# A change to a kernel

A Trainium2 kernel in Tile. Each change is traced through the code before it is run; then its result is given, and at the end why.

## The inputs

From the reference program:

~~~python
D_MODEL = 1024
BATCH = 1
SEQ = 1024
DEPTH = 1
PLE_DIM = 256
N_HEADS = 8
N_KV = 2
HPG = N_HEADS // N_KV
HEAD_DIM = 64
ROT_DIM = HEAD_DIM // 4
ROPE_THETA = 500000.0
CMP_BLOCK = 32
CMP_STRIDE = 16
CMP_HIDDEN = 128
SEL_BLOCK = 64
SEL_TOPK = 16
WINDOW = 512
Q_BLOCK = 128
CONV_CH = 512
CONV_WIDTH = 31
FFN_DIM = 2816
FFN_CONV_WIDTH = 3
EPS = 1e-6
NEG = -1e30
FORCED_SCORE = 1e6
ATT_W = N_HEADS * HEAD_DIM
KV_W = N_KV * HEAD_DIM
IN_COLS = ATT_W + 6 * KV_W + 3 * N_HEADS + 2 * CONV_CH + 2 * D_MODEL
kernel_name = "hybrid_nsa_conformer_convffn_block"
_first_inputs = setup_inputs
_narrow_inputs = setup_inputs
~~~

The reference program's inputs, by name, type and shape:

~~~text
x: float32 [1, 1024, 1024]
p: float32 [1, 1, 1024, 256]
positions: int32 [1, 1024]
norm_mix_g: float32 [1, 1024]
w_in: float32 [1, 1024, 4376]
pe_k: float32 [1, 32, 64]
pe_v: float32 [1, 32, 64]
cmp_k_w1: float32 [1, 2048, 128]
cmp_k_w2: float32 [1, 128, 64]
cmp_v_w1: float32 [1, 2048, 128]
cmp_v_w2: float32 [1, 128, 64]
conv_dw_w: float32 [1, 31, 1, 512]
conv_dw_b: float32 [1, 512]
conv_ln_g: float32 [1, 512]
conv_ln_b: float32 [1, 512]
w_a: float32 [1, 512, 1024]
w_b: float32 [1, 512, 1024]
w_o: float32 [1, 1024, 1024]
norm_ffn_g: float32 [1, 1024]
w_up: float32 [1, 1024, 5632]
ffn_dw_w: float32 [1, 3, 1, 5632]
ffn_dw_b: float32 [1, 5632]
w_down: float32 [1, 2816, 1024]
norm_ple_g: float32 [1, 1024]
w_ple_gate: float32 [1, 1024, 1024]
w_ple_proj: float32 [1, 256, 1024]
norm_final_g: float32 [1024]
~~~

## The kernel

This version passes the check below. Parts that the changes do not touch are left out, as marked.

~~~python
from contextlib import ExitStack
import numpy as np
import concourse.bass as bass
import concourse.tile as tile
from concourse import mybir
from concourse._compat import with_exitstack
F32 = mybir.dt.float32
F32R = mybir.dt.float32r
BF16 = mybir.dt.bfloat16
I32 = mybir.dt.int32
AF = mybir.ActivationFunctionType
OP = mybir.AluOpType
AX = mybir.AxisListType
P = 128
T = 1024
D = 1024
KD = D // P
NCH = T // P
FFN = 2816
NF = FFN // P
CONV_CH = 512
CONV_W = 31
NEG = -1e30
EPS = 1e-6
N_CMP = 63
FG = 2
C_Q, C_KC, C_VC, C_SEL, C_WIN, C_GLU, C_GA, C_GB = 0, 512, 640, 768, 1024, 1304, 2328, 3352
O_GMIX, O_GFFN, O_GPLE, O_GFIN = 0, 8, 16, 24
O_CW = 32
O_CB = O_CW + 4 * CONV_W
O_LG = O_CB + 4
# ... lines 32 to 36 left out
N_PAR = O_PEV + 16
# ... lines 38 to 41 left out
PI_1 = 6.28125
PI_2 = 2029.0 / 2.0 ** 20
PI_3 = TWO_PI - PI_1 - PI_2
@with_exitstack
def block_kernel(ctx, tc, xT, pT, pos, par_d, w_in, ck1, ck2, cv1, cv2, w_a, w_b, w_o, w_up, w_down,
                 w_pg, w_pp, outT):
# ... lines 48 to 54 stand in the diff
        return sb.tile(shape, dt, name=f"{tag}_{count[0]}", tag=tag, bufs=BUFS.get(tag, 1))
    PB = {}
    psum = [None, None]
    def psum_banks(**banks):
        if psum[0] is not None:
            psum[0].__exit__(None, None, None)
        psum[0] = tc.tile_pool(name="ps", bufs=1, space=bass.MemoryType.PSUM, reuse_waits="tile")
        psum[1] = psum[0].__enter__()
        PB.clear()
        PB.update(banks)
    def ps(tag, shape):
        count[0] += 1
        return psum[1].tile(shape, F32, name=f"ps{tag}_{count[0]}", tag="ps" + tag, bufs=PB[tag])
    psum_banks(A=2, PT=2, O=1, F=1)
    def f(ap):
        return ap.bitcast(F32)
    def split_w(raw, shape, hi_tag="wh", lo_tag="wl"):
        hi = t(hi_tag, shape, F32R)
        lo = t(lo_tag, shape, F32R)
        nc.scalar.activation(hi, raw, AF.Copy)
        nc.gpsimd.tensor_tensor(lo, raw, f(hi), op=OP.subtract)
        return hi, lo
    def load_w(src, shape, hi_tag="wh", lo_tag="wl", raw_tag="raw"):
        raw = t(raw_tag, shape)
        nc.sync.dma_start(raw, src)
        return split_w(raw, shape, hi_tag, lo_tag)
    def mm3(out, lh, ll, rh, rl, start, stop):
        nc.tensor.matmul(out, lh, rh, start=start, stop=False)
        nc.tensor.matmul(out, lh, rl, start=False, stop=False)
        nc.tensor.matmul(out, ll, rh, start=False, stop=stop)
    def wcols(w, c0, n, k0=0, k1=KD):
        return w[k0 * P:k1 * P, c0:c0 + n].rearrange("(k p) c -> p k c", p=P)
    par = sb.tile([P, N_PAR], F32, name="par")
    nc.sync.dma_start(par, par_d)
    ident = sb.tile([P, P], F32, name="ident")
    nc.gpsimd.memset(ident, 0.0)
    nc.gpsimd.affine_select(out=ident, in_=ident, pattern=[[-1, P]], compare_op=OP.not_equal, fill=1.0,
                            base=0, channel_multiplier=1)
    ones = sb.tile([P, 1], F32, name="ones")
    nc.vector.memset(ones, 1.0)
    Rs = sb.tile([P, T], F32, name="Rs")
    rT = sb.tile([P, NCH], F32, name="rT")
# ... lines 97 to 106 stand in the diff
            pr = ps("PT", [P, 512])
            for c in range(4):
# ... lines 109 to 150 stand in the diff
    nc.gpsimd.affine_select(out=valid, in_=valid, pattern=[[0, 1]], compare_op=OP.is_ge, fill=0.0,
                            base=-31, channel_multiplier=1)
    NP = NCH + 1
    posi = sb.tile([P, NP], I32, name="posi")
    nc.vector.memset(posi, 0)
    nc.sync.dma_start(posi[:, 0:NCH], bass.AP(tensor=pos.tensor, offset=pos.offset, ap=[[1, P], [P, NCH]]))
    nc.sync.dma_start(posi[0:N_CMP, NCH:NP],
# ... lines 158 to 164 stand in the diff
    cosT = sb.tile([P, NP, 8], F32, name="cosT")
    sinT = sb.tile([P, NP, 8], F32, name="sinT")
    ang = tg[:, 16:16 + NP * 8].rearrange("p (c i) -> p c i", i=8)
    kk = tg[:, 128:128 + NP * 8].rearrange("p (c i) -> p c i", i=8)
    nc.vector.tensor_tensor(ang, posf[:, :, None].to_broadcast([P, NP, 8]),
                            inv[:, None, :].to_broadcast([P, NP, 8]), op=OP.mult)
    nc.vector.tensor_scalar(kk, ang, 1.0 / TWO_PI, MAGIC, op0=OP.mult, op1=OP.add)
    nc.vector.tensor_scalar(kk, kk, -MAGIC, None, op0=OP.add)
    for cst in (PI_1, PI_2, PI_3):
        nc.vector.scalar_tensor_tensor(ang, kk, -cst, ang, op0=OP.mult, op1=OP.add)
    PIF = 3.1415925
    nc.vector.tensor_scalar(ang, ang, PIF, -PIF, op0=OP.min, op1=OP.max)
    nc.scalar.activation(sinT, ang, AF.Sin)
    nc.vector.tensor_scalar(ang, ang, TWO_PI / 4, None, op0=OP.add)
    nc.vector.tensor_scalar(kk, ang, PIF, -TWO_PI, op0=OP.is_gt, op1=OP.mult)
    nc.vector.tensor_tensor(ang, ang, kk, op=OP.add)
    nc.vector.tensor_scalar(ang, ang, PIF, -PIF, op0=OP.min, op1=OP.max)
# ... lines 182 to 188 stand in the diff
            if len(shape) == 4:
                return a.rearrange("p (a b c) -> p a b c", b=shape[2], c=shape[3])
            if len(shape) == 3:
                return a.rearrange("p (a b) -> p a b", b=shape[2])
            return a
        tm = [vw(a) for a in tm]
        lo = (slice(None),) * (len(shape) - 1) + (slice(0, 8),)
        hi = (slice(None),) * (len(shape) - 1) + (slice(8, 16),)
        x1, x2 = v[lo], v[hi]
        e = nc.vector
        e.tensor_tensor(tm[0], x1, cos, op=OP.mult)
        e.tensor_tensor(tm[1], x2, sin, op=OP.mult)
        e.tensor_tensor(tm[2], x2, cos, op=OP.mult)
        e.tensor_tensor(tm[3], x1, sin, op=OP.mult)
        e.tensor_tensor(x1, tm[0], tm[1], op=OP.subtract)
        e.tensor_tensor(x2, tm[2], tm[3], op=OP.add)
    def z_tile(wh, wl, o=0):
        pz = ps("A", [P, T])
        for k in range(KD):
            for hf in range(2):
                s = slice(hf * 512, (hf + 1) * 512)
                mm3(pz[:, s], wh[:, k, o:o + P], wl[:, k, o:o + P], uh[k][:, s], ul[k][:, s],
                    k == 0, k == KD - 1)
        return pz
    pending = []
# ... lines 214 to 222 stand in the diff
        a = acc[j]
        w = cw[:, j, tap:tap + 1]
        if s == 0:
            nc.vector.tensor_scalar(a, y, w, par[:, O_CB + j:O_CB + j + 1], op0=OP.mult, op1=OP.add)
        else:
            nc.vector.scalar_tensor_tensor(a[:, s:], y[:, :T - s], w, a[:, s:], op0=OP.mult, op1=OP.add)
    def start_conv(j, y):
        acc[j] = t("H", [P, T])
        conv_tap(j, y, CONV_W - 1)
    for j in range(4):
        wa = w_first if j == 0 else load_w(wcols(w_in, C_GLU + j * P, P), [P, KD, P])
# ... lines 234 to 251 stand in the diff
        st = []
        def one(c):
            n = nt[c // 2][:, c % 2, :]
            pt = ps("PT", [P, CONV_CH])
            for j in range(4):
                cc = hf * 4 + c
                nc.tensor.transpose(pt[:, j * P:(j + 1) * P], acc[j][:, cc * P:(cc + 1) * P], ident)
            nc.scalar.activation(n, pt, AF.Copy)
# ... lines 260 to 263 left out
            rs = t("lrs", [P, 1])
            nc.vector.tensor_scalar(rs, mv[:, 1:2], EPS, None, op0=OP.add)
            nc.gpsimd.tensor_tensor(rs, rs, mhalf[:, 0:1], op=OP.pow)
            nc.vector.tensor_scalar(n, n, mv[:, 0:1], rs, op0=OP.subtract, op1=OP.mult)
        def back(j):
# ... lines 269 to 278 stand in the diff
        for c in range(4):
            pending.append(lambda c=c: one(c))
        for j in range(4):
            pending.append(lambda j=j: back(j))
    ln_half(0)
    ln_half(1)
    ga_d = dr.tile([D, T], F32, name="ga_d")
    gb_d = dr.tile([D, T], F32, name="gb_d")
    for j in range(KD):
        pz = z_tile(*load_w(wcols(w_in, C_GA + j * P, P), [P, KD, P]))
        g_t = t("Q", [P, T])
# ... lines 290 to 296 stand in the diff
        pz = z_tile(*load_w(wcols(w_in, col0, P), [P, KD, P]))
        zr = t("Q", [P, T])
        nc.vector.tensor_tensor(zr, pz, Rs, op=OP.mult)
        zv = zr.rearrange("p (m two) -> p two m", two=2)
        x32 = t("Q", [P, 2, 512])
        for pr in range(2):
            for g in range(2):
                nc.scalar.activation(x32[pr * 64:(pr + 1) * 64, g, :], zv[g * 64:(g + 1) * 64, pr, :], AF.Copy)
        xh, xl = split_w(x32, [P, 2, 512], "M", "M")
        w1v = w1.rearrange("(j p) h -> p j h", p=P)
        kt = t("K", [P, 1024])
        pacc = kt[:, 0:128]
        h1 = kt[:, 128:254].rearrange("p (n g) -> p n g", g=2)
        s = kt[:, 256:382].rearrange("p (n g) -> p n g", g=2)
        w2t = kt[:, 384:448]
        kv = kt[0:64, 512:640].rearrange("p (g d) -> p g d", d=64)
        kd = kt[0:64, 640:896].rearrange("p (g a d) -> p g a d", a=2, d=64)
        phid = ps("O", [P, N_CMP, 2])
# ... lines 315 to 320 stand in the diff
                if jj == 0:
# ... lines 322 to 328 stand in the diff
                    return x[:, :, jj:jj + 8 * (N_CMP - 1) + 1:8].rearrange("p g n -> p n g")
                mm3(phid, hi[:, j, :], lo[:, j, :], mv(xh), mv(xl), jj == 0, jj == 15)
        pbias = ps("F", [P, 1])
        nc.tensor.matmul(pbias, pacc, ones, start=True, stop=True)
        bias = t("cbias", [P, 1])
        nc.vector.tensor_copy(bias, pbias)
        nc.scalar.activation(h1, phid, AF.Identity, bias=bias)
        nc.vector.tensor_tensor(s, h1, h1, op=OP.mult)
        nc.vector.tensor_scalar(s, s, 0.044715, 1.0, op0=OP.mult, op1=OP.add)
        nc.vector.tensor_tensor(s, s, h1, op=OP.mult)
        nc.scalar.activation(s, s, AF.Tanh, scale=float(np.sqrt(2.0 / np.pi)))
        nc.vector.scalar_tensor_tensor(h1, s, 1.0, h1, op0=OP.add, op1=OP.mult)
        nc.sync.dma_start(w2t, w2)
        po = ps("F", [64, 2, 64])
# ... lines 343 to 345 left out
        nc.scalar.activation(kv[0:N_CMP], po[0:N_CMP], AF.Copy, scale=0.5)
        if is_k:
            rope(kv[:, :, 0:16], cosT[0:64, NCH:NP, :].to_broadcast([64, 2, 8]),
                 sinT[0:64, NCH:NP, :].to_broadcast([64, 2, 8]), [64, 2, 8])
            pk = ps("F", [P, 2, 64])
            nc.vector.tensor_copy(kd, kv[:, :, None, :].to_broadcast([64, 2, 2, 64]))
            for g in range(2):
                nc.tensor.transpose(pk[:, g, :], kd[:, g].rearrange("p a d -> p (a d)"), ident[0:64, 0:64])
            nc.scalar.activation(kcmp, pk, AF.Copy)
            nc.vector.tensor_tensor(kcmp[64:P], pk[64:P], f(kcmp[64:P]), op=OP.subtract)
        else:
# ... lines 357 to 365 stand in the diff
        for c in range(NCH):
            pz = ps("F" if c % 2 else "O", [P, n])
            for k in range(KD):
                wh, wl = hs[k // 4]
# ... lines 370 to 376 stand in the diff
        for g in range(2):
            kst[br, g] = t("K", [P, T], F32R)
        def evac(c, pz):
            z = zt[c // 4]
            nc.scalar.activation(z[:, c % 4, :], pz[:, 0:256], AF.Copy, scale=rT[:, c:c + 1])
            if n > 256:
                nc.scalar.activation(gates[:, c, :], pz[:, 256:n], AF.Tanh, scale=rTh[:, c:c + 1])
# ... lines 384 to 386 left out
            kview = z[:, :, 0:P].rearrange("p c (g d) -> p c g d", d=64)[:, :, :, 0:16]
            cs = slice(h4 * 4, h4 * 4 + 4)
            rope(kview, cosT[:, cs, None, :].to_broadcast([P, 4, 2, 8]),
                 sinT[:, cs, None, :].to_broadcast([P, 4, 2, 8]), [P, 4, 2, 8])
            vst[br, h4] = v = t("V", [P, 4, 2, P], F32R)
# ... lines 392 to 404 stand in the diff
        token_cols(c0, n, tags, evac)
    kv_branch("win", C_WIN, 280, ("wh", "wl"))
    kv_branch("sel", C_SEL, 256, ("Q", "PT"))
    nc.vector.tensor_scalar(gates, gates, 0.5, 0.5, op0=OP.mult, op1=OP.add)
    q_d = dr.tile([2, T, 256], F32, name="q_d")
    for g in range(2):
        def evac_q(c, pz, g=g):
            z = t("M", [P, 4, 64])
            nc.scalar.activation(z, pz, AF.Copy, scale=rTs[:, c:c + 1])
            rope(z[:, :, 0:16], cosT[:, c, None, :].to_broadcast([P, 4, 8]),
                 sinT[:, c, None, :].to_broadcast([P, 4, 8]), [P, 4, 8])
# ... lines 416 to 549 stand in the diff
    for j in range(4):
        cr = t("M", [P, T])
        nc.sync.dma_start(cr, c_d[j * P:(j + 1) * P, :])
        hi, lo = t("U", [P, T], F32R), t("U", [P, T], F32R)
        nc.scalar.activation(hi, cr, AF.Copy, scale=0.5)
        nc.vector.scalar_tensor_tensor(lo, cr, 0.5, f(hi), op0=OP.mult, op1=OP.subtract)
        ch.append(hi)
        cl.append(lo)
    def half_k(wd, j, xh, xl, w):
        pz = ps("A", [P, T])
        o = (j % 2) * P
        for k in range(4):
            for hf in range(2):
                s = slice(hf * 512, (hf + 1) * 512)
                mm3(pz[:, s], w[0][:, k, o:o + P], w[1][:, k, o:o + P], xh[k][:, s], xl[k][:, s], k == 0, k == 3)
        return pz
    for j in range(KD):
        if j % 2 == 0:
            w = load_w(wcols(w_b, j * P, 256, 0, 4), [P, 4, 256])
        pz = half_k(w_b, j, ch, cl, w)
        g_t = t("M", [P, T])
        nc.sync.dma_start(g_t, gb_d[j * P:(j + 1) * P, :])
        b = t("U", [P, T])
        nc.vector.scalar_tensor_tensor(b, g_t, 1.0, pz, op0=OP.add, op1=OP.mult)
        tb.append(b)
    oh, ol = [], []
    for k in range(4):
        hi, lo = t("K", [P, T], F32R), t("V", [P, T], F32R)
        nc.scalar.activation(hi, oT[k], AF.Copy)
# ... lines 579 to 585 stand in the diff
            w = load_w(wcols(w_a, j * P, 256, 0, 4), [P, 4, 256])
        pz = half_k(w_a, j, oh, ol, w)
        g_t = t("M", [P, T])
        nc.sync.dma_start(g_t, ga_d[j * P:(j + 1) * P, :])
        nc.vector.scalar_tensor_tensor(g_t, g_t, 1.0, pz, op0=OP.add, op1=OP.mult)
        nc.gpsimd.tensor_tensor(g_t, g_t, tb[j], op=OP.add)
        hi, lo = t(mtags[2 * j], [P, T], F32R), t(mtags[2 * j + 1], [P, T], F32R)
        nc.scalar.activation(hi, g_t, AF.Copy, scale=0.5)
        nc.vector.scalar_tensor_tensor(lo, g_t, 0.5, f(hi), op0=OP.mult, op1=OP.subtract)
        mh.append(hi)
        ml.append(lo)
# ... lines 597 to 603 stand in the diff
        nc.sync.dma_start(ht, xT[j * P:(j + 1) * P, :])
        pz = ps("A", [P, T])
        for k in range(KD):
            for hf in range(2):
                s = slice(hf * 512, (hf + 1) * 512)
                mm3(pz[:, s], w[0][:, k, :], w[1][:, k, :], mh[k][:, s], ml[k][:, s], k == 0, k == KD - 1)
# ... lines 610 to 616 stand in the diff
    def up_tile(cc):
        w = load_w(wcols(w_up, cc * P, P), [P, KD, P])
        pz = ps("A", [P, T])
        for k in range(KD):
            for hf in range(2):
                s = slice(hf * 512, (hf + 1) * 512)
                mm3(pz[:, s], w[0][:, k, :], w[1][:, k, :], vh[k][:, s], vl[k][:, s], k == 0, k == KD - 1)
        zr = t("U", [P, T])
        nc.vector.tensor_tensor(zr, pz, Rs, op=OP.mult)
        a = t("U", [P, T])
        fw = par[:, O_FW + 3 * cc:O_FW + 3 * cc + 3]
        nc.scalar.activation(a, zr, AF.Identity, scale=fw[:, 2:3], bias=par[:, O_FB + cc:O_FB + cc + 1])
# ... lines 629 to 642 stand in the diff
    def down_group(cs, fs):
        ws = [load_w(w_down[c * P:(c + 1) * P, :], [P, D], "Q", "PT") for c in cs]
        for j in range(KD):
            for hf in range(2):
                s = slice(hf * 512, (hf + 1) * 512)
                pd = ps("O" if hf else "PT", [P, 512])
                for i in range(len(cs)):
                    js = slice(j * P, (j + 1) * P)
                    mm3(pd, ws[i][0][:, js], ws[i][1][:, js], fs[i][0][:, s], fs[i][1][:, s], i == 0,
                        i == len(cs) - 1)
                nc.vector.tensor_tensor(h[j][:, s], h[j][:, s], pd, op=OP.add)
# ... lines 654 to 660 stand in the diff
    down_group(*prev)
    ph, pl = [], []
# ... lines 663 to 680 stand in the diff
        w = load_w(wcols(w_pg, j * P, P), [P, KD, P])
        pz = ps("A", [P, T])
        for k in range(KD):
            for hf in range(2):
                s = slice(hf * 512, (hf + 1) * 512)
                mm3(pz[:, s], w[0][:, k, :], w[1][:, k, :], vh[k][:, s], vl[k][:, s], k == 0, k == KD - 1)
        g_t = t("U", [P, T])
        nc.vector.tensor_tensor(g_t, pz, Rs, op=OP.mult)
        nc.scalar.activation(g_t, g_t, AF.Tanh, scale=0.5)
        for hf in range(2):
            s = slice(hf * 512, (hf + 1) * 512)
            pp = ps("O" if hf else "PT", [P, 512])
            o = (j % 4) * P
            for k in range(2):
# ... lines 695 to 706 stand in the diff
        nc.vector.scalar_tensor_tensor(h[j], h[j], par[:, O_GFIN + j:O_GFIN + j + 1], Rs, op0=OP.mult,
                                       op1=OP.mult)
        nc.sync.dma_start(outT[j * P:(j + 1) * P, :], h[j])
def kernel(x, p, positions, norm_mix_g, w_in, pe_k, pe_v, cmp_k_w1, cmp_k_w2, cmp_v_w1, cmp_v_w2, conv_dw_w,
           conv_dw_b, conv_ln_g, conv_ln_b, w_a, w_b, w_o, norm_ffn_g, w_up, ffn_dw_w, ffn_dw_b, w_down,
# ... lines 712 to 714 left out
    def cols(v):
# ... lines 716 to 719 left out
    packed = np.concatenate([
        cols(norm_mix_g[0]), cols(norm_ffn_g[0]), cols(norm_ple_g[0]), cols(norm_final_g),
        taps(conv_dw_w[0], CONV_W), cols(conv_dw_b[0]), cols(conv_ln_g[0]), cols(conv_ln_b[0]),
        taps(ffn_dw_w[0], 3), cols(ffn_dw_b[0]), cols(pe_k[0]), cols(pe_v[0])], axis=1)
    ins = [("xT", np.asarray(x)[0].T), ("pT", np.asarray(p)[0, 0].T), ("pos", np.asarray(positions)[0]),
           ("par", packed), ("w_in", w_in[0]), ("ck1", cmp_k_w1[0]), ("ck2", cmp_k_w2[0]),
# ... lines 726 to 729 left out
    for name, a in ins:
        a = np.ascontiguousarray(a)
        arrays[f"in_{name}"] = a
        args.append(nc.dram_tensor(f"in_{name}", a.shape, mybir.dt.from_np(a.dtype), kind="ExternalInput").ap())
    args.append(nc.dram_tensor("outT", (D, T), F32, kind="ExternalOutput").ap())
# ... lines 735 to 738 left out
~~~

## The check

Each version is built for the chip and then run in the instruction-level simulator with its race detector on. The run must end, and the outputs must be finite and agree with the reference within bounds. A version can fail by a data race, a semaphore race, a deadlock, NaN or inf, wrong values, a read of memory that it has not written, or a refusal by the build. The simulator fills memory that was never written with NaN and refuses most reads of bytes that still belong to an earlier tile. Tile gives a tile its slot at its first write; tiles of one tag take their slots in the order in which the code first writes them, while other ready work may be reordered; a deadlock over slots is found when the kernel is built.

## Change 1, to the kernel above

~~~diff
--- before.py
+++ after.py
@@ -48,7 +48,7 @@
     nc = tc.nc
     sb = ctx.enter_context(tc.tile_pool(name="sb", bufs=1))
     dr = ctx.enter_context(tc.tile_pool(name="dr", bufs=1, space=bass.MemoryType.DRAM))
-    BUFS = {"U": 16, "K": 4, "V": 4, "P": 6, "Q": 2, "PT": 2, "H": 4, "M": 4, "raw": 2, "wh": 2, "wl": 2}
+    BUFS = {"sums": 3, "nm": 4, "rr": 3, "U": 16, "K": 4, "V": 4, "PS": 4, "PW": 4, "Q": 2, "PT": 2, "H": 4, "M": 4, "raw": 2, "wh": 2, "wl": 2}
     count = [0]
     def t(tag, shape, dt=F32):
         count[0] += 1
@@ -97,10 +97,11 @@
     rTs = sb.tile([P, NCH], F32, name="rTs")
     mhalf = sb.tile([P, NCH], F32, name="mhalf")
     nc.vector.memset(mhalf, -0.5)
+    HALF = [slice(0, 512), slice(512, 1024)]
     def rstd(sq):
         pt = ps("F", [P, NCH])
         for c in range(NCH):
-            nc.tensor.matmul(pt[:, c:c + 1], sq[:, c * P:(c + 1) * P], ones, start=True, stop=True)
+            nc.tensor.matmul(pt[:, c:c + 1], sq[c // 4][:, (c % 4) * P:(c % 4 + 1) * P], ones, start=True, stop=True)
         nc.vector.tensor_scalar(rT, pt, 1.0 / D, EPS, op0=OP.mult, op1=OP.add)
         nc.gpsimd.tensor_tensor(rT, rT, mhalf, op=OP.pow)
         for hf in range(2):
@@ -109,42 +110,51 @@
                 cc = hf * 4 + c
                 nc.tensor.matmul(pr[:, c * P:(c + 1) * P], rT[:, cc:cc + 1].to_broadcast([P, P]), ident,
                                  start=True, stop=True)
-            nc.scalar.activation(Rs[:, hf * 512:(hf + 1) * 512], pr, AF.Copy)
-    def stream_in(j, src, goff, uh, ul, sq, tag="U"):
+            nc.scalar.activation(Rs[:, HALF[hf]], pr, AF.Copy)
+    def split_gain(j, src, goff, uh, ul):
         g = par[:, goff + j:goff + j + 1]
         nc.scalar.activation(uh, src, AF.Copy, scale=g)
         nc.vector.scalar_tensor_tensor(ul, src, g, f(uh), op0=OP.mult, op1=OP.subtract)
-        if j == 0:
-            nc.scalar.activation(sq, src, AF.Square)
-        else:
-            s = t(tag, [P, T])
-            nc.scalar.activation(s, src, AF.Square)
-            nc.gpsimd.tensor_tensor(sq, sq, s, op=OP.add)
+    def new_sq():
+        return [t("PW", [P, 512]) for _ in range(2)]
+    def add_sq(j, src, sq, eng):
+        for hf in range(2):
+            if j == 0:
+                nc.scalar.activation(sq[hf], src[:, HALF[hf]], AF.Square)
+            else:
+                s = t("PW", [P, 512])
+                nc.scalar.activation(s, src[:, HALF[hf]], AF.Square)
+                eng.tensor_tensor(sq[hf], sq[hf], s, op=OP.add)
     uh = [t("U", [P, T], F32R) for _ in range(KD)]
     ul = [t("U", [P, T], F32R) for _ in range(KD)]
-    sq = t("PT", [P, T])
+    sq = new_sq()
+    xts = []
     w_first = load_w(wcols(w_in, C_GLU, P), [P, KD, P])
     for k in range(KD):
         xt = t("H" if k < 4 else "M", [P, T])
         nc.sync.dma_start(xt, xT[k * P:(k + 1) * P, :])
-        stream_in(k, xt, O_GMIX, uh[k], ul[k], sq, "PT")
+        split_gain(k, xt, O_GMIX, uh[k], ul[k])
+        xts.append(xt)
+    for k in range(KD):
+        add_sq(k, xts[k], sq, nc.vector)
     rstd(sq)
     nc.vector.tensor_scalar(rTs, rT, 0.125, None, op0=OP.mult)
     rTh = sb.tile([P, NCH], F32, name="rTh")
     nc.vector.tensor_scalar(rTh, rT, 0.5, None, op0=OP.mult)
-    scr = t("P", [P, T])
-    msk = sb.tile([P, 9, P], BF16, name="msk")
+    scr = t("Q", [P, T])
+    msk = sb.tile([P, 6, P], BF16, name="msk")
     nc.gpsimd.memset(scr, 0.0)
     nc.gpsimd.affine_select(out=scr[:, 0:P], in_=scr[:, 0:P], pattern=[[-1, P]], compare_op=OP.is_ge,
                             fill=NEG, base=0, channel_multiplier=1)
     nc.gpsimd.affine_select(out=scr[:, P:2 * P], in_=scr[:, P:2 * P], pattern=[[1, P]],
                             compare_op=OP.is_gt, fill=NEG, base=0, channel_multiplier=-1)
-    cms = scr[:, 512:1024].rearrange("p (c n) -> p c n", n=64)
-    nc.gpsimd.affine_select(out=cms, in_=cms, pattern=[[P, NCH], [-16, 64]], compare_op=OP.is_ge,
-                            fill=NEG, base=-31, channel_multiplier=1)
+    cms = scr[:, 512:632]
+    nc.gpsimd.affine_select(out=cms, in_=cms, pattern=[[-16, 120]], compare_op=OP.is_ge, fill=NEG,
+                            base=16 * 56 - 31, channel_multiplier=1)
     nc.vector.memset(msk, 0.0)
-    nc.vector.tensor_copy(msk[:, 7:9, :], scr[:, 0:2 * P].rearrange("p (a b) -> p a b", b=P))
-    cmask = sb.tile([P, NCH, 64], BF16, name="cmask")
+    nc.vector.tensor_copy(msk[:, 5, :], scr[:, 0:P])
+    nc.vector.tensor_copy(msk[:, 0, :], scr[:, P:2 * P])
+    cmask = sb.tile([P, 120], BF16, name="cmask")
     nc.vector.tensor_copy(cmask, cms)
     valid = sb.tile([P, 1], F32, name="valid")
     nc.gpsimd.memset(valid, 1.0)
@@ -158,7 +168,7 @@
                       bass.AP(tensor=pos.tensor, offset=pos.offset + 31, ap=[[16, N_CMP], [1, 1]]))
     posf = sb.tile([P, NP], F32, name="posf")
     nc.vector.tensor_copy(posf, posi)
-    tg = t("P", [P, 256])
+    tg = t("PW", [P, 256])
     inv = tg[:, 0:8]
     for i in range(8):
         nc.vector.memset(inv[:, i:i + 1], INV_FREQ[i])
@@ -182,7 +192,7 @@
     nc.scalar.activation(cosT, ang, AF.Sin)
     def rope(v, cos, sin, shape):
         n = int(np.prod(shape[1:]))
-        tm = t("P", [P, 4, 64])
+        tm = t("PW", [P, 4, 64])
         tm = [tm[:, i, :] for i in range(4)]
         def vw(a):
             a = a[:shape[0], :n]
@@ -214,9 +224,8 @@
     def bg(n):
         for _ in range(min(n, len(pending))):
             pending.pop(0)()
-    cw = sb.tile([P, 4, CONV_W], F32, name="cw")
-    nc.vector.tensor_scalar(cw, par[:, O_CW:O_CW + 4 * CONV_W].rearrange("p (j k) -> p j k", k=CONV_W), 0.5,
-                            None, op0=OP.mult)
+    nc.vector.tensor_scalar(par[:, O_CW:O_CB], par[:, O_CW:O_CB], 0.5, None, op0=OP.mult)
+    cw = par[:, O_CW:O_CB].rearrange("p (j k) -> p j k", k=CONV_W)
     acc = [None] * 4
     def conv_tap(j, y, tap):
         s = CONV_W - 1 - tap
@@ -234,18 +243,16 @@
         pa = z_tile(*wa)
         ya = t("Q", [P, T])
         nc.vector.tensor_tensor(ya, pa, Rs, op=OP.mult)
-        bg(4)
         wb = load_w(wcols(w_in, C_GLU + 512 + j * P, P), [P, KD, P])
         pb = z_tile(*wb)
         yb = t("Q", [P, T])
         nc.vector.tensor_tensor(yb, pb, Rs, op=OP.mult)
         nc.scalar.activation(yb, yb, AF.Tanh, scale=0.5)
-        y = t("P", [P, T])
+        y = t("PS", [P, T])
         nc.vector.scalar_tensor_tensor(y, yb, 1.0, ya, op0=OP.add, op1=OP.mult)
         pending.append(lambda j=j, y=y: start_conv(j, y))
         for tap in range(CONV_W - 2, -1, -1):
             pending.append(lambda j=j, y=y, tap=tap: conv_tap(j, y, tap))
-        bg(4)
     c_d = dr.tile([CONV_CH, T], F32, name="c_d")
     def ln_half(hf):
         nt = [t("PT", [P, 2, CONV_CH]) for _ in range(2)]
@@ -269,10 +276,10 @@
             pt = ps("PT", [P, 512])
             for c in range(4):
                 nc.tensor.transpose(pt[:, c * P:(c + 1) * P], nt[c // 2][:, c % 2, j * P:(j + 1) * P], ident)
-            v = t("P", [P, 512])
+            v = t("PW", [P, 512])
             nc.scalar.activation(v, pt, AF.Identity, scale=par[:, O_LG + j:O_LG + j + 1],
                                  bias=par[:, O_LB + j:O_LB + j + 1])
-            th = t("P", [P, 512])
+            th = t("PW", [P, 512])
             nc.scalar.activation(th, v, AF.Tanh, scale=0.5)
             nc.vector.scalar_tensor_tensor(v, th, 1.0, v, op0=OP.add, op1=OP.mult)
             nc.sync.dma_start(c_d[j * P:(j + 1) * P, hf * 512:(hf + 1) * 512], v)
@@ -290,7 +297,6 @@
         nc.vector.tensor_tensor(g_t, pz, Rs, op=OP.mult)
         nc.scalar.activation(g_t, g_t, AF.Tanh, scale=0.5)
         nc.sync.dma_start(ga_d[j * P:(j + 1) * P, :], g_t)
-        bg(6)
     kcmp = sb.tile([P, 2, 64], F32R, name="kcmp")
     vcmp = sb.tile([64, 2, P], F32R, name="vcmp")
     def compress(col0, w1, w2, ope, is_k):
@@ -315,6 +321,7 @@
         for h8 in range(2):
             raw = t("raw", [P, 8, P])
             nc.sync.dma_start(raw, w1v[:, h8 * 8:(h8 + 1) * 8, :])
+            hi, lo = split_w(raw, [P, 8, P], "V", "V")
             for j in range(8):
                 jj = h8 * 8 + j
                 pe = par[:, ope + jj:ope + jj + 1]
@@ -322,7 +329,6 @@
                     nc.vector.tensor_scalar(pacc, raw[:, j, :], pe, None, op0=OP.mult)
                 else:
                     nc.vector.scalar_tensor_tensor(pacc, raw[:, j, :], pe, pacc, op0=OP.mult, op1=OP.add)
-            hi, lo = split_w(raw, [P, 8, P])
             for j in range(8):
                 jj = h8 * 8 + j
                 def mv(x):
@@ -357,9 +363,7 @@
             nc.scalar.activation(vcmp[:, :, 0:64], kv, AF.Copy)
             nc.vector.tensor_tensor(vcmp[:, :, 64:P], kv, f(vcmp[:, :, 0:64]), op=OP.subtract)
     compress(C_KC, ck1, ck2, O_PEK, True)
-    bg(8)
     compress(C_VC, cv1, cv2, O_PEV, False)
-    bg(8)
     gates = sb.tile([P, NCH, 24], F32, name="gates")
     def token_cols(c0, n, tags, evac):
         hs = [load_w(wcols(w_in, c0, n, h * 4, h * 4 + 4), [P, 4, n], *tags) for h in range(2)]
@@ -370,7 +374,6 @@
                 cs = slice(c * P, (c + 1) * P)
                 mm3(pz, uh[k][:, cs], ul[k][:, cs], wh[:, k % 4, :], wl[:, k % 4, :], k == 0, k == KD - 1)
             evac(c, pz)
-            bg(1)
     kst, vst = {}, {}
     def kv_branch(br, c0, n, tags):
         zt = [t("M", [P, 4, 256]) for _ in range(2)]
@@ -392,13 +395,13 @@
             vz = z[:, :, P:256].rearrange("p c (g d) -> p c g d", d=64)
             nc.scalar.activation(v[:, :, :, 0:64], vz, AF.Copy)
             nc.gpsimd.tensor_tensor(v[:, :, :, 64:P], vz, f(v[:, :, :, 0:64]), op=OP.subtract)
-            kd = t("P", [P, 4, 2, 2, 64])
-            for a in range(2):
-                nc.scalar.activation(kd[:, :, :, a, :], z[:, :, 0:P].rearrange("p c (g d) -> p c g d", d=64), AF.Copy)
             for g in range(2):
+                kd = t("PW", [P, 4, 2, 64])
+                for a in range(2):
+                    nc.scalar.activation(kd[:, :, a, :], z[:, :, g * 64:(g + 1) * 64], AF.Copy)
                 pk = ps("PT", [P, 512])
                 for i in range(4):
-                    nc.tensor.transpose(pk[:, i * P:(i + 1) * P], kd[:, i, g].rearrange("p a d -> p (a d)"), ident)
+                    nc.tensor.transpose(pk[:, i * P:(i + 1) * P], kd[:, i].rearrange("p a d -> p (a d)"), ident)
                 dst = kst[br, g][:, h4 * 512:(h4 + 1) * 512]
                 nc.scalar.activation(dst, pk, AF.Copy)
                 nc.vector.tensor_tensor(dst[64:P], pk[64:P], f(dst[64:P]), op=OP.subtract)
@@ -416,134 +419,223 @@
             nc.sync.dma_start(q_d[g, c * P:(c + 1) * P, :], z)
         token_cols(C_Q + g * 256, 256, (("wh", "wl"), ("Q", "PT"))[g], evac_q)
     bg(len(pending))
-    psum_banks(S=3, PT=3, O=1, F=1)
+    psum_banks(S=2, PT=3, O=2, F=1)
     nc.vector.tensor_scalar(gates[:, 0, 0:8], gates[:, 0, 0:8], valid, None, op0=OP.mult)
     oT = [t("H", [P, T]) for _ in range(4)]
-    def gb_half(j, hf, w):
-        pz = ps("F", [P, 512])
-        s = slice(hf * 512, (hf + 1) * 512)
-        for k in range(KD):
-            mm3(pz, w[0][:, k, :], w[1][:, k, :], uh[k][:, s], ul[k][:, s], k == 0, k == KD - 1)
-        g_t = t("M", [P, 512])
-        nc.vector.tensor_tensor(g_t, pz, Rs[:, s], op=OP.mult)
-        nc.scalar.activation(g_t, g_t, AF.Tanh, scale=0.5)
-        nc.sync.dma_start(gb_d[j * P:(j + 1) * P, s], g_t)
-    def attend(c, g):
+    jobs = [(c, g, pair) for c in range(NCH) for g in range(2) for pair in range(2)]
+    quota = [20, 18, 15, 12, 9, 8, 8, 6]
+    delayed = {}
+    clock = [0]
+    def later(n, fn):
+        delayed.setdefault(clock[0] + n, []).append(fn)
+    def tick():
+        for fn in delayed.pop(clock[0], []):
+            fn()
+        clock[0] += 1
+    def gate_matmuls():
+        nxt = load_w(wcols(w_in, C_GB, P), [P, KD, P])
+        for j in range(KD):
+            w = nxt
+            for hf in range(2):
+                if hf == 0 and j + 1 < KD:
+                    jn = C_GB + (j + 1) * P
+                    nxt = load_w(wcols(w_in, jn, P), [P, KD, P])
+                pz = ps("F", [P, 512])
+                s = slice(hf * 512, (hf + 1) * 512)
+                for k in range(KD):
+                    for i, (wa, ua) in enumerate(((w[0], uh), (w[0], ul), (w[1], uh))):
+                        nc.tensor.matmul(pz, wa[:, k, :], ua[k][:, s], start=k == 0 and i == 0,
+                                         stop=k == KD - 1 and i == 2)
+                        if not (k == KD - 1 and i == 2):
+                            yield
+                def out(j=j, s=s, pz=pz):
+                    g_t = t("M", [P, 512])
+                    nc.vector.tensor_tensor(g_t, pz, Rs[:, s], op=OP.mult)
+                    def out2():
+                        nc.scalar.activation(g_t, g_t, AF.Tanh, scale=0.5)
+                        nc.sync.dma_start(gb_d[j * P:(j + 1) * P, s], g_t)
+                    later(1, out2)
+                later(0, out)
+                yield
+    filler = gate_matmuls()
+    def blocks_of(br, c):
+        lo = 0 if br == "sel" or c < 4 else c - 4
+        return list(range(lo, c + 1))
+    def runs_of(br, c):
+        bl = blocks_of(br, c)
+        n = len(bl)
+        if br == "win" and n == 5:
+            return [(bl[0], 2, 0, 0), (bl[2], 3, 2 * P, 3)]
+        if n <= 4:
+            return [(bl[0], n, 0, 6 - n)]
+        n0 = (n + 1) // 2
+        return [(bl[0], n0, 0, 1), (bl[n0], n - n0, n0 * P, 6 - n + n0)]
+    Qs, probs, pOs, pcs = {}, {}, {}, {}
+    mrow = msk.rearrange("p a b -> p (a b)")
+    def q_load(c, g):
         qr = t("M", [P, 4, 2, 64])
         qv = q_d[g, c * P:(c + 1) * P, :].rearrange("p (h d) -> p h d", d=64)
         for a in range(2):
             nc.sync.dma_start(qr[:, :, a, :], qv)
+        Qs[c, g] = qr
+    def q_prep(c, g):
+        qr = Qs[c, g]
         pq = ps("PT", [P, 4, P])
         for h in range(4):
             nc.tensor.transpose(pq[:, h, :], qr[:, h].rearrange("p a d -> p (a d)"), ident)
-        Q = t("Q", [P, 4, 2, P], F32R)
+        Q = Qs[c, g] = t("Q", [P, 4, 2, P], F32R)
         nc.scalar.activation(Q[:, :, 0, :], pq, AF.Copy)
         nc.vector.tensor_tensor(Q[:, :, 1, :], pq, f(Q[:, :, 0, :]), op=OP.subtract)
-        probs = {}
-        def blocks_of(br):
-            if br == "sel" or c < 4:
-                return list(range(c + 1))
-            return [c - 3, c - 2, c - 1, c, c - 4]
-        def branch(br, b, pair):
-            K = kst[br, g]
-            blocks = blocks_of(br)
-            W = len(blocks) * P
-            m0 = (8 - W // P) if (br == "sel" or c < 4) else 4
-            mrow = msk.rearrange("p a b -> p (a b)")[:, m0 * P:m0 * P + W]
-            runs = []
-            for i in blocks:
-                if runs and runs[-1][0] + runs[-1][1] == i and runs[-1][1] < 4:
-                    runs[-1][1] += 1
-                else:
-                    runs.append([i, 1])
-            sums = t("sums", [P, 2])
+    def score_steps(c, g, pair):
+        steps = []
+        for b, br in ((1, "sel"), (2, "win")):
+            runs = runs_of(br, c)
+            W = len(blocks_of(br, c)) * P
+            st = {}
+            def step(a, r, br=br, b=b, runs=runs, W=W, st=st):
+                Q, K = Qs[c, g], kst[br, g]
+                h = 2 * pair + a
+                if r == 0:
+                    if a == 0:
+                        st["sums"] = t("sums", [P, 2])
+                    st["p"] = probs[c, g, br, h] = t("PS", [P, T]) if br == "sel" else t("PW", [P, 640])
+                    st["nm"] = t("nm", [P, 2])
+                p, nm, sums = st["p"], st["nm"], st["sums"]
+                i0, n, o, m0 = runs[r]
+                pS = ps("S", [P, 512])
+                for v in range(2):
+                    nc.tensor.matmul(pS[:, :n * P], Q[:, h, v, :], K[:, i0 * P:(i0 + n) * P], start=v == 0,
+                                     stop=v == 1)
+                nc.vector.tensor_tensor_reduce(out=p[:, o:o + n * P], in0=pS[:, :n * P],
+                                               in1=mrow[:, m0 * P:(m0 + n) * P], scale=-1.0,
+                                               scalar=nm[:, 0:1] if r else 3e38, op0=OP.add, op1=OP.min,
+                                               accum_out=nm[:, r:r + 1])
+                if r + 1 < len(runs):
+                    return
+                def ex():
+                    nc.scalar.activation(p[:, :W], p[:, :W], AF.Exp, bias=nm[:, r:r + 1], scale=-1.0,
+                                         accum_out=sums[:, a:a + 1])
+                later(1, ex)
+                if a == 1:
+                    def norm():
+                        rr = t("rr", [P, 2])
+                        nc.vector.reciprocal(rr, sums)
+                        for x in range(2):
+                            y = probs[c, g, br, 2 * pair + x]
+                            i = b * 8 + g * 4 + 2 * pair + x
+                            nc.gpsimd.tensor_scalar(y[:, :W], y[:, :W], rr[:, x:x + 1], gates[:, c, i:i + 1],
+                                                    op0=OP.mult, op1=OP.mult)
+                    later(2, norm)
             for a in range(2):
-                h = 2 * pair + a
-                p = t("P", [P, T])
-                nm = t("nm", [P, 2])
-                o = 0
-                for r, (i0, n) in enumerate(runs):
-                    pS = ps("S", [P, 512])
-                    for v in range(2):
-                        nc.tensor.matmul(pS[:, :n * P], Q[:, h, v, :], K[:, i0 * P:(i0 + n) * P],
-                                         start=v == 0, stop=v == 1)
-                    nc.vector.tensor_tensor_reduce(out=p[:, o:o + n * P], in0=pS[:, :n * P],
-                                                   in1=mrow[:, o:o + n * P], scale=-1.0,
-                                                   scalar=nm[:, 0:1] if r else 3e38,
-                                                   op0=OP.add, op1=OP.min, accum_out=nm[:, r:r + 1])
-                    o += n * P
-                nc.scalar.activation(p[:, :W], p[:, :W], AF.Exp, bias=nm[:, r:r + 1], scale=-1.0,
-                                     accum_out=sums[:, a:a + 1])
-                probs[br, h] = p
-            rr = t("rr", [P, 2])
-            nc.vector.reciprocal(rr, sums)
-            for a in range(2):
-                p = probs[br, 2 * pair + a]
-                i = b * 8 + g * 4 + 2 * pair + a
-                nc.gpsimd.tensor_scalar(p[:, :W], p[:, :W], rr[:, a:a + 1], gates[:, c, i:i + 1], op0=OP.mult,
-                                        op1=OP.mult)
-        def cmp_branch():
-            pS = ps("PT", [P, 4, 64])
-            for h in range(4):
-                for v in range(2):
-                    nc.tensor.matmul(pS[:, h, :], Q[:, h, v, :], kcmp[:, g, :], start=v == 0, stop=v == 1)
-            p = t("M", [P, 4, 64])
-            nm = t("nmc", [P, 4])
-            sums = t("sumc", [P, 4])
-            nc.vector.tensor_tensor(p, pS, cmask[:, c, None, :].to_broadcast([P, 4, 64]), op=OP.add)
-            nc.vector.tensor_reduce(nm, p, AX.X, OP.max)
-            nc.gpsimd.tensor_tensor(p, p, nm[:, :, None].to_broadcast([P, 4, 64]), op=OP.subtract)
+                for r in range(len(runs)):
+                    steps.append(lambda a=a, r=r, step=step: step(a, r))
+        return steps
+    def cmp_scores(c, g):
+        Q = Qs[c, g]
+        pS = ps("S", [P, 4, 64])
+        for h in range(4):
+            for v in range(2):
+                nc.tensor.matmul(pS[:, h, :], Q[:, h, v, :], kcmp[:, g, :], start=v == 0, stop=v == 1)
+        p = pcs[c, g] = t("M", [P, 4, 64])
+        nm = t("nmc", [P, 4])
+        sums = t("sumc", [P, 4])
+        nc.vector.tensor_tensor(p, pS, cmask[:, None, 56 - 8 * c:120 - 8 * c].to_broadcast([P, 4, 64]), op=OP.add)
+        nc.vector.tensor_reduce(nm, p, AX.X, OP.max)
+        nc.gpsimd.tensor_tensor(p, p, nm[:, :, None].to_broadcast([P, 4, 64]), op=OP.subtract)
+        def b1():
             nc.scalar.activation(p, p, AF.Exp)
+        def b2():
             nc.vector.tensor_reduce(sums, p, AX.X, OP.add)
             rr = t("rrc", [P, 4])
             nc.vector.reciprocal(rr, sums)
             for h in range(4):
                 nc.gpsimd.tensor_scalar(p[:, h, :], p[:, h, :], rr[:, h:h + 1],
                                         gates[:, c, g * 4 + h:g * 4 + h + 1], op0=OP.mult, op1=OP.mult)
-            return p
-        pc = cmp_branch()
-        pO = ps("O", [P, 4, P])
+        later(1, b1)
+        later(2, b2)
+    def cmp_out(c, g):
+        pc = pcs[c, g]
         pT_ = ps("PT", [P, 4, P])
         for h in range(4):
             nc.tensor.transpose(pT_[0:64, h, :], pc[:, h, :], ident)
         pt = t("PT", [P, 2, 4, P], F32R)
         nc.scalar.activation(pt[0:64, 0], pT_[0:64], AF.Copy)
         nc.vector.tensor_tensor(pt[0:64, 1], pT_[0:64], f(pt[0:64, 0]), op=OP.subtract)
-        for a in range(2):
-            nc.tensor.matmul(pO, vcmp[:, g, :], pt[0:64, a], start=a == 0, stop=False, skip_group_check=True)
-        for pair in range(2):
-            branch("sel", 1, pair)
-            branch("win", 2, pair)
-            todo = [(br, i, kb) for br in ("sel", "win") for i, kb in enumerate(blocks_of(br))]
-            cols = slice(2 * pair, 2 * pair + 2)
-            for n in range(0, len(todo), 2):
-                two = todo[n:n + 2]
-                m = len(two)
-                pT_ = ps("PT", [P, 2, 2, P])
-                for x, (br, i, kb) in enumerate(two):
-                    for a in range(2):
-                        nc.tensor.transpose(pT_[:, x, a, :], probs[br, 2 * pair + a][:, i * P:(i + 1) * P], ident)
-                pt = t("PT", [P, 2, 2, 2, P], F32R)
-                nc.scalar.activation(pt[:, 0, :m], pT_[:, :m], AF.Copy)
+        def pv():
+            pO = pOs[c, g] = ps("O", [P, 4, P])
+            for a in range(2):
+                nc.tensor.matmul(pO, vcmp[:, g, :], pt[0:64, a], start=a == 0, stop=False, skip_group_check=True)
+        later(1, pv)
+    def out_steps(c, g, pair):
+        todo = [(br, i, kb) for br in ("sel", "win") for i, kb in enumerate(blocks_of(br, c))]
+        cols = slice(2 * pair, 2 * pair + 2)
+        def step(n):
+            two = todo[n:n + 2]
+            m = len(two)
+            last = n + 2 >= len(todo)
+            pT_ = ps("PT", [P, 2, 2, P])
+            for x, (br, i, kb) in enumerate(two):
+                for a in range(2):
+                    nc.tensor.transpose(pT_[:, x, a, :], probs[c, g, br, 2 * pair + a][:, i * P:(i + 1) * P], ident)
+            pt = t("PT", [P, 2, 2, 2, P], F32R)
+            nc.scalar.activation(pt[:, 0, :m], pT_[:, :m], AF.Copy)
+            def rest():
                 nc.vector.tensor_tensor(pt[:, 1, :m], pT_[:, :m], f(pt[:, 0, :m]), op=OP.subtract)
+            def pv():
+                pO = pOs[c, g]
                 for x, (br, i, kb) in enumerate(two):
                     for a in range(2):
                         nc.tensor.matmul(pO[:, cols], vst[br, kb // 4][:, kb % 4, g, :], pt[:, a, x], start=False,
-                                         stop=n + x == len(todo) - 1 and a == 1, skip_group_check=True)
+                                         stop=last and x == m - 1 and a == 1, skip_group_check=True)
+                if last and pair == 1:
+                    later(1, lambda: flush(c, g))
+            later(1, pv)
+            return rest
+        return [lambda n=n: step(n) for n in range(0, len(todo), 2)]
+    def flush(c, g):
+        pO = pOs[c, g]
         tm = t("M", [64, 4, P])
         nc.scalar.activation(tm, pO[64:P], AF.Copy)
-        for par_ in range(2):
-            for hh in range(2):
-                h = 2 * hh + par_
-                nc.vector.tensor_tensor(oT[2 * g + hh][par_ * 64:(par_ + 1) * 64, c * P:(c + 1) * P],
-                                        pO[0:64, h, :], tm[:, h, :], op=OP.add)
-    steps = [(c, g) for c in range(NCH) for g in range(2)]
-    for n, (c, g) in enumerate(steps):
-        attend(c, g)
-        j, hf = divmod(n, 2)
-        if hf == 0:
-            w = load_w(wcols(w_in, C_GB + j * P, P), [P, KD, P])
-        gb_half(j, hf, w)
+        def add():
+            for par_ in range(2):
+                for hh in range(2):
+                    h = 2 * hh + par_
+                    nc.vector.tensor_tensor(oT[2 * g + hh][par_ * 64:(par_ + 1) * 64, c * P:(c + 1) * P],
+                                            pO[0:64, h, :], tm[:, h, :], op=OP.add)
+        later(1, add)
+    with tc.manual_schedule(engines={nc.tensor.engine, nc.scalar.engine, nc.vector.engine, nc.gpsimd.engine}):
+        q_load(0, 0)
+        q_load(0, 1)
+        q_prep(0, 0)
+        for i in range(-1, len(jobs)):
+            outs = out_steps(*jobs[i]) if i >= 0 else []
+            sc = score_steps(*jobs[i + 1]) if i + 1 < len(jobs) else []
+            n = max(len(outs), len(sc), 4)
+            fill = quota[jobs[max(i, 0)][0]] if i >= 0 else 0
+            if i >= 0 and i + 1 == len(jobs):
+                fill = 400
+            for s in range(n):
+                rest = None
+                k = s - (n - len(outs))
+                if i >= 0 and s == 0 and jobs[i][2] == 0:
+                    cmp_out(*jobs[i][:2])
+                if 0 <= k < len(outs):
+                    rest = outs[k]()
+                if s < len(sc):
+                    sc[s]()
+                if rest is not None:
+                    rest()
+                if i + 1 < len(jobs) and s == n // 2 and jobs[i + 1][2] == 0:
+                    cmp_scores(*jobs[i + 1][:2])
+                if i + 2 < len(jobs) and s == n - 2 and jobs[i + 2][2] == 0:
+                    q_prep(*jobs[i + 2][:2])
+                if i + 4 < len(jobs) and s == n - 1 and jobs[i + 4][2] == 0:
+                    q_load(*jobs[i + 4][:2])
+                for _ in range(fill * (s + 1) // n - fill * s // n):
+                    next(filler, None)
+                tick()
+        while delayed:
+            tick()
     psum_banks(A=2, PT=2, O=1, F=1)
     tb = []
     ch, cl = [], []
@@ -579,7 +671,7 @@
         nc.vector.tensor_tensor(lo, oT[k], f(hi), op=OP.subtract)
         oh.append(hi)
         ol.append(lo)
-    mtags = ["P"] * 6 + ["Q"] * 2 + ["PT"] * 2 + ["U"] * 6
+    mtags = ["PS"] * 4 + ["Q"] * 2 + ["PT"] * 2 + ["U"] * 8
     mh, ml = [], []
     for j in range(KD):
         if j % 2 == 0:
@@ -597,7 +689,7 @@
     h = []
     vh, vl = [], []
     u2tags = ["K"] * 4 + ["V"] * 4 + ["U"] * 8
-    sq2 = t("U", [P, T])
+    sq2 = new_sq()
     for j in range(KD):
         w = load_w(wcols(w_o, j * P, P), [P, KD, P])
         ht = t("H" if j < 4 else "M", [P, T])
@@ -610,7 +702,8 @@
         nc.vector.tensor_tensor(ht, ht, pz, op=OP.add)
         h.append(ht)
         hi, lo = t(u2tags[2 * j], [P, T], F32R), t(u2tags[2 * j + 1], [P, T], F32R)
-        stream_in(j, ht, O_GFFN, hi, lo, sq2)
+        split_gain(j, ht, O_GFFN, hi, lo)
+        add_sq(j, ht, sq2, nc.gpsimd)
         vh.append(hi)
         vl.append(lo)
     rstd(sq2)
@@ -629,14 +722,14 @@
         nc.vector.scalar_tensor_tensor(a[:, 1:], zr[:, :T - 1], fw[:, 1:2], a[:, 1:], op0=OP.mult, op1=OP.add)
         nc.vector.scalar_tensor_tensor(a[:, 2:], zr[:, :T - 2], fw[:, 0:1], a[:, 2:], op0=OP.mult, op1=OP.add)
         return a
-    def up_pair(c):
+    def up_pair(c, tag):
         a = up_tile(c)
         g_t = up_tile(NF + c)
         th = t("U", [P, T])
         nc.scalar.activation(th, g_t, AF.Tanh, scale=0.5)
         nc.vector.scalar_tensor_tensor(a, th, 1.0, a, op0=OP.add, op1=OP.mult)
         nc.gpsimd.tensor_tensor(a, a, g_t, op=OP.mult)
-        hi, lo = t("P", [P, T], F32R), t("P", [P, T], F32R)
+        hi, lo = t(tag, [P, T], F32R), t(tag, [P, T], F32R)
         nc.scalar.activation(hi, a, AF.Copy, scale=0.5)
         nc.vector.scalar_tensor_tensor(lo, a, 0.5, f(hi), op0=OP.mult, op1=OP.subtract)
         return hi, lo
@@ -654,7 +747,7 @@
     prev = None
     for g0 in range(0, NF, FG):
         cs = list(range(g0, min(g0 + FG, NF)))
-        fs = [up_pair(c) for c in cs]
+        fs = [up_pair(c, "PS" if (g0 // FG) % 2 else "U") for c in cs]
         if prev is not None:
             down_group(*prev)
         prev = (cs, fs)
@@ -663,18 +756,19 @@
     for k in range(2):
         raw = t("raw", [P, T])
         nc.sync.dma_start(raw, pT[k * P:(k + 1) * P, :])
-        hi, lo = split_w(raw, [P, T], "P", "P")
+        hi, lo = split_w(raw, [P, T], "PS", "PS")
         ph.append(hi)
         pl.append(lo)
-    sq3 = t("U", [P, T])
+    sq3 = new_sq()
     vh, vl = [], []
     for j in range(KD):
         hi, lo = t(u2tags[2 * j], [P, T], F32R), t(u2tags[2 * j + 1], [P, T], F32R)
-        stream_in(j, h[j], O_GPLE, hi, lo, sq3)
+        split_gain(j, h[j], O_GPLE, hi, lo)
+        add_sq(j, h[j], sq3, nc.gpsimd)
         vh.append(hi)
         vl.append(lo)
     rstd(sq3)
-    sq4 = t("U", [P, T])
+    sq4 = new_sq()
     for j in range(KD):
         if j % 4 == 0:
             wp = load_w(wcols(w_pp, j * P, 512, 0, 2), [P, 2, 512], "Q", "PT")
@@ -695,12 +789,7 @@
                 mm3(pp, wp[0][:, k, o:o + P], wp[1][:, k, o:o + P], ph[k][:, s], pl[k][:, s], k == 0, k == 1)
             nc.vector.scalar_tensor_tensor(g_t[:, s], g_t[:, s], 1.0, pp, op0=OP.add, op1=OP.mult)
         nc.vector.scalar_tensor_tensor(h[j], g_t, 0.5, h[j], op0=OP.mult, op1=OP.add)
-        if j == 0:
-            nc.scalar.activation(sq4, h[j], AF.Square)
-        else:
-            s_ = t("U", [P, T])
-            nc.scalar.activation(s_, h[j], AF.Square)
-            nc.gpsimd.tensor_tensor(sq4, sq4, s_, op=OP.add)
+        add_sq(j, h[j], sq4, nc.vector)
     rstd(sq4)
     psum[0].__exit__(None, None, None)
     for j in range(KD):
~~~

### Trace

**Step 1. The hunks in order.**
- BUFS: P (6) becomes PS (4) and PW (4); sums, nm and rr become 3, 4 and 3.
- Squares: two 512-column PW halves; `rstd` indexes `sq[c // 4]`; `stream_in` is split in two.
- Masks: msk has 6 blocks, cmask has 120 columns, scr moves to Q.
- `tg` and rope temporaries move to PW.
- `cw` becomes a view of par; y moves to PS; several `bg` calls go.
- compress: the split moves earlier, into V.
- kv_branch: kd is per g, in PW.
- Attention: PSUM S=2, PT=3, O=2, F=1; a software pipeline with `later`/`tick`, a filler generator, and `manual_schedule` on four engines.
- Tail: new tags for mixer, FFN and PLE tiles.

**Step 2. Does SBUF still fit?** Old P is 6·4096 = 24576 B. New is 4·4096 + 4·2560 = 26624, so +2048. msk saves 768, cmask 768 and cw 512 after padding, so −2048. Seven more small slots add 224.
Large tags: U 65536; K, V, PS, H, M 16384 each (81920); PW 10240; Q and PT 16384; raw, wh, wl at 2·4480 each, 26880. That makes 200960.
Singles are about 11648: par 1504 if the unseen offsets hold LB, FW, FB and the PEs, Rs 4096, ident 512, msk 1536, vcmp 1024, gates 768, the rest small. The total is about 212608. The Trainium skill's SBUF page gives 224 − 16 KiB, which is about 208 KiB. It fits narrowly.

**Step 3. PSUM.** 2+3+2+1 = 8 banks, and each tile is at most 2 KiB.

**Step 4. Startup.** `new_sq` holds two PW slots and `s` rotates in the other two. `xts` takes 4 H and 4 M, the exact slot counts, all released after `add_sq`. `sq[c // 4][:, (c % 4) * P...]` covers all 8 chunks.

**Step 5. Masks.** cmask column 56−8c+n gives 865 + p − 16(56−8c+n) = p + 128c − 16n − 31, the old condition. Slices are 56:120 at c=0 and 0:64 at c=7. For a five-block window, runs `(bl[0], 2, 0, 0)` and `(bl[2], 3, 2 * P, 3)` read mask blocks 0,1 and 3,4,5: edge, zero, zero, zero, diagonal. For sel with n=8 the runs use 1..4 and 2..5. Correct.

**Step 6. Convolution.** `par[:, O_CW:O_CB]` is halved once and the bias is outside it. The four y tiles fill PS until `bg(len(pending))`, and nothing else wants PS before then. The `nt` tiles get their slots at their first write, in `one`. The compress split fits V: [P,8,P] is 4096 B, and vst comes later. The kd views and transposes agree in shape.

**Step 7. Score timing.** `later(k)` at a step runs in the tick at the end of the step k later. At c=3 (n=4) the last win step is s=3, its `ex` runs at the end of the next s=0 and its `norm` at the end of s=1. Win is first read at s=2. At c=2 the mixed step is also s=2. At c=7, n=8 and outputs start at s=1 on sel, normalised already; only the last job, with no scores beside it, has n=7 and starts at s=0, its sel normalised too. These orders hold. PS and PW hold two jobs' pairs, 4 slots each. Q has J and J+2 live, 2 slots.

**Step 8. Is the compressed probability normalised before `cmp_out`?** For i=−1, n=4 and `s == n // 2` is s=2, clock 2. `later(1, b1)` is key 3 and `later(2, b2)` key 4. At i=0, s=0, clock 4, `cmp_out(*jobs[i][:2])` is traced in the body and key 4 is popped only afterwards by `tick()`. So `nc.tensor.transpose(pT_[0:64, h, :], pc[:, h, :], ident)` reads exp values neither divided by their sum nor gated, and b2 writes p too late. With n=8, b2 runs at s=6 and is in time. Rows of the early chunks would be finite and wrong. This fault needs a built kernel to show.

**Step 9. Can the fixed engine orders be built?** The single F bank is the tightest. The filler needs 24 `next` calls per pz; the 24th does `later(0, out)`, and `out` is traced in the tick. If a 25th comes in the same step, its first matmul waits for F on `out`, a Vector instruction traced later. Alone that is harmless: at i=1, s=0, calls 21..25 cross 24, and the Vector instructions ahead of `out` need nothing from Tensor past that matmul.

**Step 10. Which steps also have a Scalar or Vector instruction waiting for a later Tensor instruction?** SBUF tag PT has 2 slots, and each `pt` is held until its `pv`, one step later. At c=3 there are 8 blocks, 4 output steps, n=4 and k=s. For job i=12 (c=3, g=0, pair 0):
- s=0: `cmp_out` writes a pt, whose pv runs in the tick of s=1. Output step 0 writes another, whose pv is in the same tick. The pt from i=11, s=3 ends in the tick of s=0.
- s=1: output step 1 writes a third pt through `nc.scalar.activation(pt[:, 0, :m], ...)`. Both slots belong to tiles whose last readers are the pv matmuls in the tick of s=1. The copy waits for one of those matmuls.

**Step 11. Filler position there.** Jobs 0–3 take 80 calls, 4–7 take 72 and 8–11 take 60: 212 in all. Job 12 has quota 12 over n=4, three per step. s=0 takes calls 213–215; s=1 takes 216–218. 216 = 9·24, so call 216 finishes the ninth pz and registers `out`, and call 217 first-writes the tenth in the same step.

**Step 12. The cycle.** Tensor order at i=12, s=1: transposes, scores, call 216, call 217, then the tick's pv. Vector order: the score reduce, `rest()`, then `out` in the tick.
- Call 217 waits for the F slot, thus for `out`.
- `out` follows `rest` on Vector, and `rest` reads `pt[:, 0, :m]`, so it waits for the Scalar copy.
- The copy waits for a PT slot, thus for a pv matmul.
- Both pv matmuls follow call 217 on Tensor.
The block `tc.manual_schedule(engines={nc.tensor.engine, nc.scalar.engine, nc.vector.engine, ...})` takes all three engines, and by its name keeps their written order. The cycle then closes, with no other slot to use.

**Step 13. The rest, briefly.** O: the old pO ends at `add` in s=2 while the next starts in s=1, covered by 2 banks. The S tiles are read at once. Quotas reach 378 before the last job, so 400 finishes the filler. In the tail, PS and U alternate between groups, and mixer tags total 16 tiles.

**Step 14. Weighing.** Two faults stand. The slot cycle at job 12 follows from fixed order and is met while the kernel is built. The late `b2` gives wrong values only in a run. The forecast is a deadlock over slots; were the order not held, wrong values would be expected.

Verdict before the run: it deadlocks (chance of passing: 3 in 100).

### Result

The version deadlocked.

~~~text
DeadlockException: Deadlock detected!
Tile H_1559_8031 (needed by I-8032, InstDMACopy from kernel.py::696) is waiting for a slot of tag 'H' of pool 'sb' (bufs=4); all of that tag's slots are held by H_354_3028, H_355_3029, H_356_3030, H_357_3031.
Tile raw_1466_7463 (needed by I-7464, InstDMACopy from kernel.py::79) is waiting for a slot of tag 'raw' of pool 'sb' (bufs=2); all of that tag's slots are held by raw_803_4731, raw_976_5431.
Tile psF_741_4479 (needed by I-4480, InstMatmult from kernel.py::447) is waiting for a slot of tag 'psF' of pool 'ps' (bufs=1); all of that tag's slots are held by psF_692_4276.
Tile PT_737_4469 (needed by I-4470, InstActivation from kernel.py::581) is waiting for a slot of tag 'PT' of pool 'sb' (bufs=2); all of that tag's slots are held by PT_728_4431, PT_730_4439.
If the tiles on a line above must be live at the same time, raise bufs= for their tag or give some of them another tag.
  line 824, in kernel: with tile.TileContext(nc) as tc:
~~~

## Trying a fix

Steps 10 to 12 found this cycle: `psF_741` waits on `psF_692`, while `PT_737` waits on `PT_728` and `PT_730`, released by the pv matmuls in the tick. One repair is to trace the filler after those matmuls and `out` before its next call. Step 8's late `b2` needs mending too.

~~~diff
--- before.py
+++ after.py
@@ -455,6 +455,6 @@
                         nc.scalar.activation(g_t, g_t, AF.Tanh, scale=0.5)
                         nc.sync.dma_start(gb_d[j * P:(j + 1) * P, s], g_t)
-                    later(1, out2)
-                later(0, out)
+                    later(0, out2)
+                out()
                 yield
     filler = gate_matmuls()
@@ -626,5 +626,5 @@
                 if rest is not None:
                     rest()
-                if i + 1 < len(jobs) and s == n // 2 and jobs[i + 1][2] == 0:
+                if i + 1 < len(jobs) and s == (n - 1) // 2 and jobs[i + 1][2] == 0:
                     cmp_scores(*jobs[i + 1][:2])
                 if i + 2 < len(jobs) and s == n - 2 and jobs[i + 2][2] == 0:
@@ -632,7 +632,7 @@
                 if i + 4 < len(jobs) and s == n - 1 and jobs[i + 4][2] == 0:
                     q_load(*jobs[i + 4][:2])
+                tick()
                 for _ in range(fill * (s + 1) // n - fill * s // n):
                     next(filler, None)
-                tick()
         while delayed:
             tick()
~~~

Call 217 now follows both pv matmuls on Tensor and waits only for an `out` already traced, so the F bank no longer closes a cycle. `out2` still falls in the following tick. With n=4, `cmp_scores` moves to s=1 and `b2` to the tick of s=3, before `cmp_out`. M holds at most a query, a `pc`, a `tm` and a `g_t`, which is four. SBUF is unchanged but narrow. Unseen lines and later jobs, never yet run, are the main risk. Chance of passing: 80 in 100.

The patched version passed the check.

The run confirms that the patched kernel builds and gives right values, not on a chip. It cures the order cycle for the check. Gate matmuls no longer fill the place before a step's `pv` matmuls. Moving `cmp_scores` also shifts n=8, which was already in time. No hunk was run alone. The forecast's `M` count allows "a query", yet two are loaded before the first `q_prep`; the total stays within four.

## Why change 1 failed

A tile may be asked for before its slot's last reader is traced only if nothing that this reader waits for, directly or through other engines, stands behind the request in the fixed order of its engine. That those engines keep their written order comes from its name and the deadlock.

Before the change, `attend` issued each `pv` group right after its copies, and `gb_half` each gate tile's Vector read right after its matmuls.

The second rule is for values: a deferred write must be traced before its reader. `cmp_scores` at s=2 of n=4 breaks it.

On a chip. The build stops while the instructions are being ordered, so no program exists and nothing reaches a chip.

The trace in hindsight. The first forecast was right. Steps 10 to 12 decided it, and the tile names fit them: after `PT_730` come four tiles of the score step, the `rrc` tile of the late `b2`, a transpose bank, `PT_737`, three more score tiles, then `psF_741`. The recount also agrees: 80+72+60 = 212 calls, and 216 = 9·24. The message's `H` and `raw` lines name later requests, whose slots are held by `oT` tiles and by later weight loads, all behind the stuck attention; they follow from the cycle and do not cause it.

Step 12 guessed that `manual_schedule` "by its name" keeps the written order; the deadlock supports that. Step 2 rested on left-out parameter offsets, and the passing build bears out that SBUF fits.

Step 8's late `b2` never had a run of its own. By the code it is real for n=4, and the patched version lacks it: `s == (n - 1) // 2` puts `b2` in the tick of s=3, before `cmp_out`.

To carry over. When a software pipeline fixes engine order and defers the instructions that free slots, list each engine's order in the steps where a new tile has to wait for a slot of its tag, and check that no release it waits for depends, directly or through other engines, on an instruction written later on its own engine. Tags with few slots come first, but one slot is not the condition: `PT` had two. Count the tiles of each small tag at the step where two producers coincide. Check also that each deferred write is traced before its reader at every step count the loop takes; the shortest leaves the least room.
